# A change to a kernel

A Trainium2 kernel in raw Bass. Each change is traced through the code before it is run; then its result is given, and at the end why.

## The inputs

From the reference program:

~~~python
D_MODEL = 1024
BATCH = 1
SEQ = 256
DEPTH = 1
CHUNK = 64
N_META = 16
Q_BLOCK = 128
HEAD_DIM = 64
ROPE_DIM = HEAD_DIM // 4
ROPE_THETA = 500000.0
SB_HEADS = 8
DSA_HEADS = 8
KV_LATENT = 128
NOPE_DIM = HEAD_DIM - ROPE_DIM
IDX_HEADS = 8
IDX_DIM = 64
TOPK_MAX = 256
N_GROUPS = 4
EXP_PER_GROUP = 8
N_EXPERTS = N_GROUPS * EXP_PER_GROUP
TOP_E = 2
D_EXPERT = 512
EXPERT_BLOCK = 128
NORM_EPS = 1e-6
SB_W = SB_HEADS * HEAD_DIM
DSA_W = DSA_HEADS * HEAD_DIM
SPLITS = (SB_W, SB_W, SB_W, DSA_W, KV_LATENT, ROPE_DIM, IDX_HEADS * IDX_DIM, IDX_DIM, IDX_HEADS, D_MODEL, D_MODEL)
IN_WIDTH = 3 * SB_W + DSA_W + KV_LATENT + ROPE_DIM + IDX_HEADS * IDX_DIM + IDX_DIM + IDX_HEADS + 2 * D_MODEL
DEPTH_2 = 2
PAD = Q_BLOCK - N_META
N_A_LAYERS = DEPTH_2 // 2
N_B_LAYERS = DEPTH_2 - N_A_LAYERS
RMS_EPS = 1e-6
GN_EPS = 1e-5
ROPE_THETA_2 = 10000.0
MASK_VALUE = -1e30
RET_HEADS = 4
RET_QK_DIM = D_MODEL // RET_HEADS
RET_V_DIM = 2 * D_MODEL // RET_HEADS
MLA_HEADS = 8
def setup_inputs(seed=0):
    out = dict(first_inputs(seed))
    for name, value in second_inputs(seed + 1).items():
        if name != "x":
            out[name + "_2"] = value
    return out
def setup_inputs(seed=0):
    import zlib
    import numpy as np
    out = dict(_drawn_inputs(seed))
    spreads = {}
    factors = {'norm_ffn_g': 2.832,
     'b_group': 8.0,
     'b_router': 6.598,
     'norm_mix_g_2': 4.588,
     'norm_ffn_g_2': 4.977,
     'ret_gn_g_2': 8.0,
     'mla_norm_kv_g_2': 8.0,
     'mla_kv_a_norm_g_2': 8.0,
     'mla_q_a_norm_g_2': 8.0,
     'final_g_2': 2.786}
    for name, (base, spread) in spreads.items():
        noise = np.random.default_rng([zlib.crc32(name.encode()), seed]).standard_normal(out[name].shape)
        drawn = base * np.exp(spread * noise) if base else spread * noise
        out[name] = __import__('jax').numpy.asarray(drawn.astype(out[name].dtype))
    for name, factor in factors.items():
        out[name] = (out[name] * factor).astype(out[name].dtype)
    return out
~~~

## The kernel

This version passes the check below. Parts that the changes do not touch are left out, as marked.

~~~python
from contextlib import ExitStack
import numpy as np
import concourse.bass as bass
from concourse import mybir
F32 = mybir.dt.float32
F32R = mybir.dt.float32r
I32 = mybir.dt.int32
ALU = mybir.AluOpType
ACT = mybir.ActivationFunctionType
AX = mybir.AxisListType
P = 128
D = 1024
META = 16
SEQ = 256
T = META + SEQ
CHUNK = 64
KB = D // P
# ... lines 18 to 21 left out
NG, EPG = 4, 8
NE = NG * EPG
DE = 512
TOP_E = 2
WIN = 32
NT = SEQ // P
OVER = SEQ * TOP_E // WIN
ITEMS = NE + OVER
# ... lines 30 to 35 stand in the diff
BIG = 1e30
KEY_TILES = [(0, 128), (128, 112), (240, 32)]
KEY_COLS = [(0, 128), (128, 128), (240, 32)]
QRY_TILES = [(16, 144), (144, 272)]
# ... lines 40 to 43 left out
SLABS = ([("w_in_qa", 32), ("w_in_ka", 32), ("w_in_va", 32), ("w_in_qb", 32), ("w_in_misc", 32),
          ("w_in_qi", 32), ("w_in_ga", 32), ("w_in_ga", 32), ("w_in_gb", 32), ("w_in_gb", 32),
          ("w_up_a", 32), ("w_up_b", 32), ("w_o", 32), ("w_o", 32)]
         + [("ret_qk", 32)] * 4 + [("ret_v", 32)] * 4 + [("ret_gate", 32)] * 4 + [("ret_o", 32)] * 4
# ... lines 48 to 51 left out
FIRST_SLAB = {}
# ... lines 53 to 56 left out
MLA_KEYS = [144, T]
# ... lines 58 to 79 left out
UNIT0 = {}
FREED = []
# ... lines 82 to 84 left out
    UNIT0[_name] = len(FREED)
# ... lines 86 to 100 left out
def program(nc, a, out):
    base0 = 16512
    top = 229368
    def place(name, shape, offset, dt=F32):
        return nc.alloc_sbuf_tensor_at(name, [P] + shape, dt, offset=offset)
# ... lines 106 to 115 left out
    H, ident, ones, rot, cosw, sinw, gains, rs = fixed.values()
    R0 = at
    def raw(n):
        return RAWX if n == N_FIRST else RAW[n % 3]
    def wl_of(n):
        return WL[n % 2] if n < N_FIRST else WL[(n + 1) % 2]
    def region(name, shape, off, dt=F32):
        assert R0 + off + 4 * int(np.prod(shape)) <= top, (name, R0 + off + 4 * int(np.prod(shape)) - top)
        return place(name, shape, R0 + off, dt)
    B = 4 * T
    UH = region("UH", [KB, T], 0, F32R)
    UL = region("UL", [KB, T], 8 * B, F32R)
# ... lines 128 to 164 left out
    SMALL = region("SMALL", [96], 83584)
# ... lines 166 to 196 left out
    ro += -(-4 * (ITEMS + 1) // 32) * 32
    UMT = region("UMT", [KB, T], 55680)
    UMA = region("UMA", [T], 64384)
    RQ = region("RQ", [8, T], 17408)
# ... lines 201 to 207 stand in the diff
    ST = [region(f"ST{i}", [3, T], 3264 * i) for i in range(2)]
    RO = [region("RO_even", [4, T], 6528), region("RO_odd", [4, T], 17408)]
    RSQ = [region("RSQ_even", [4, T], 10880), region("RSQ_odd", [4, T], 26112)]
    GRS = region("GRS", [T], 15232)
    RHI = region("RHI", [16, T], 59392, F32R)
    RLO = [region(f"RLO{h}", [4, T], 34816 + 6144 * h, F32R) for h in range(RH)]
    G2 = region("G2", [KB, P], 43392)
    RS1 = region("RS1", [T], 47488)
    NACC1 = region("NACC1", [T], 48576)
    SQ3 = region("SQ3", [KB, T], 64384)
# ... lines 218 to 225 stand in the diff
    ACCQ = region("ACCQ", [T], 76544)
    RQS = region("RQS", [T], 82752)
    TH = region("TH", [FB, T], 17408, F32R)
    TL = region("TL", [FB, T], 41344, F32R)
# ... lines 230 to 255 left out
    with ExitStack() as ctx:
        def sem(name):
            return ctx.enter_context(nc.semaphore(name))
        PS = ctx.enter_context(nc.psum_tensor("PS", [P, 8, 512], F32))
        raw_full = [sem(f"raw_full{i}") for i in range(3)]
        lo_first = sem("lo_first")
        hi_done = sem("hi_done")
        lo_done = sem("lo_done")
        unit_done = sem("unit_done")
        freed = {"act": sem("freed_act"), "dve": sem("freed_dve")}
# ... lines 266 to 272 stand in the diff
        tt_mm, tt_done = sem("tt_mm"), sem("tt_done")
        sb_z, sb_l, sb_spm, sb_x, sb_e, sb_am, sb_y, sb_yh, sb_yd = (
            sem(x) for x in ("sb_z", "sb_l", "sb_spm", "sb_x", "sb_e", "sb_am", "sb_y", "sb_yh", "sb_yd"))
        ix_mm, ix_relu, ix_used, ix_neg = sem("ix_mm"), sem("ix_relu"), sem("ix_used"), sem("ix_neg")
        at_l, at_m, at_b, at_e, at_p, at_t, at_ca = (
            sem(x) for x in ("at_l", "at_m", "at_b", "at_e", "at_p", "at_t", "at_ca"))
        z_done, z_hi, z_lo = sem("z_done"), sem("z_hi"), sem("z_lo")
        rt_exp, rt_gd, rt_m = sem("rt_exp"), sem("rt_gd"), sem("rt_m")
        perm_done, tbl_done, ka_zero, diag_done = (
            sem(x) for x in ("perm_done", "tbl_done", "ka_zero", "diag_done"))
        xp_full = [sem(f"xp_full{i}") for i in range(6)]
        xd_done, xw_done, xh_done, xs_done, xt_done, xhid_done, xtr_done, xht_done, xy_done, xye_done, gt_done, xc_done = (
            sem(x) for x in ("xd_done", "xw_done", "xh_done", "xs_done", "xt_done", "xhid_done", "xtr_done",
                             "xht_done", "xy_done", "xye_done", "gt_done", "xc_done"))
        moe_hidden, moe_out, perm_half, dst_done, gt_half, slot_done = (
            sem(x) for x in ("moe_hidden", "moe_out", "perm_half", "dst_done", "gt_half", "slot_done"))
# ... lines 289 to 296 stand in the diff
        rlo_last = sem("rlo_last")
        hi_piece, lo_piece = sem("hi_piece"), sem("lo_piece")
        acc_done, rs_done, col_mm, col_done, msq_done, xm_done, g2_done, h_new, f_gate, gate_t, hg_done, out_done = (
            sem(x) for x in ("acc_done", "rs_done", "col_mm", "col_done", "msq_done", "xm_done", "g2_done",
                             "h_new", "f_gate", "gate_t", "hg_done", "out_done"))
        f_sig, f_hi, f_lo = (sem(x) for x in ("f_sig", "f_hi", "f_lo"))
        stored = sem("stored")
# ... lines 304 to 306 left out
        def gbank(g):
            return PS[:, g % 4, :]
        def sbank(s):
            return PS[:, 4 + s, :]
        @block.sync
        def _(sp):
            def load(dst, src, s):
                sp.dma_start(dst, src).then_inc(s, 16)
# ... lines 315 to 320 stand in the diff
            load(ones[:], a["c_ones"], norm_in)
            load(H[:, 4:8, :], a["h_first"][:, 4:8, :], h_in2)
            load(gains[:], a["gains"], norm_in)
            slab(0)
            load(ident[:], a["c_ident"], const_in)
            load(rot[:], a["rot_dsa"], const_in)
            load(cosw[:], a["cos_dsa"], const_in)
            load(sinw[:], a["sin_dsa"], const_in)
            for n in (1, 2):
                slab(n)
            load(SBM[:], a["sb_mask"], sb_in)
# ... lines 332 to 335 left out
            sp.wait_ge(unit_done, SLAB_UNITS[9])
# ... lines 337 to 341 left out
            sp.wait_ge(sb_yd, HEADS)
# ... lines 343 to 347 left out
            sp.wait_ge(unit_done, UNIT0["wo"])
            for name in ("RB", "DESC", "utri", "THR", "IOTA", "WRT", "EBASE", "SLOT"):
                load(small[name][:], a["m_" + name], moe_in)
            sp.wait_ge(lo_done, N_FIRST)
            expert(0, 0)
            load(XPT[2][:], a["w2"][0], xp_full[2])
            sp.wait_ge(freed["dve"], FREED[UNIT0["wo"] + 7][1])
# ... lines 355 to 359 left out
            load(sinw[:], a["sin_ret"], tab2_in)
            sp.wait_ge(nrm_done, 16)
            load(H[:, :, 0:META], a["meta2"], meta2_in)
            sp.wait_ge(tbl_done, 1)
            items = sp.value_load(TBL[0:1, ITEMS:ITEMS + 1], min_val=NE // 2, max_val=ITEMS // 2) * 2
            with sp.Fori(2, items, 2) as i:
                for s in range(2):
                    e = sp.value_load(TBL[0:1, bass.ds(i + s, 1)], min_val=0, max_val=NE - 1)
                    sp.wait_ge(xh_done, i + (s - 1))
                    expert(e, s)
                    sp.wait_ge(xy_done, i + (s - 1))
# ... lines 371 to 392 stand in the diff
            load(NEG2[:], a["neg"], mla_in)
            for n in range(FIRST_SLAB["kv_c"], len(SLABS)):
                slab(n)
            for half in range(2):
                k = slice(4 * half, 4 * half + 4)
                sp.wait_ge(out_done, 4 * (half + 1))
                load(out[:, k, :], OUT[:, k, META:], stored)
            sp.wait_ge(stored, 32)
        @block.tensor
        def _(pe):
            def bank_free(g):
                if g >= 4:
                    eng, count = FREED[g - 4]
                    pe.wait_ge(freed[eng], count)
            def product(g, n, at_, nk, xh, xl, ready={}, c0=0):
                bank_free(g)
                wh, wl = WH[n % 2], wl_of(n)
                for k in range(nk):
# ... lines 411 to 413 left out
                    for j, (w, x) in enumerate(((wh, xh), (wh, xl), (wl, xh))):
                        mm = pe.matmul(gbank(g)[:, c0:T], w[:, c:c + P], x(k)[:, c0:],
                                       start=(k == 0 and j == 0), stop=(k == nk - 1 and j == 2))
                mm.then_inc(unit_done, 1)
            def slab_ready(n):
                pe.wait_ge(lo_done, n + 1)
            def token_major(g, n, nk, width, col, xh, xl, t0):
                bank_free(g)
                for k in range(nk):
                    c = k * width + col
# ... lines 424 to 429 stand in the diff
                if n < P:
                    return pe.matmul(dst, src, ident[0:m, 0:m], start=first, stop=True, skip_group_check=True)
                return pe.matmul(dst, src, ident[0:m, 0:m], start=first, stop=True, is_transpose=True,
                                 skip_group_check=True)
            def norm_step(sq, k, nb, c0=0):
                summed[0] += 1
                pe.wait_ge(sq_done, summed[0])
                mm = pe.matmul(sbank(0)[:, c0:T], ones[:], sq[:, k, c0:], start=(k == 0), stop=(k == nb - 1))
# ... lines 438 to 442 left out
            def products_as_split(g, count, n, nk, xh, xl, parts, c0=0, before=lambda k: None):
# ... lines 444 to 446 left out
                for k in range(nk):
# ... lines 448 to 451 left out
                    for u in range(count):
                        c = (u * nk + k) * P
                        for j, (w, x) in enumerate(((wh, xh), (wh, xl), (wl, xh))):
                            mm = pe.matmul(gbank(g + u)[:, c0:T], w[:, c:c + P], x(k)[:, c0:],
                                           start=(k == 0 and j == 0), stop=(k == nk - 1 and j == 2))
                        if k == nk - 1:
                            mm.then_inc(unit_done, 1)
            def total(count, acc, bank, c0=0):
                pe.wait_ge(acc_done, count)
                pe.matmul(bank[:, c0:T], ones[:], acc[:, c0:], start=True, stop=True).then_inc(ssq_done, 1)
            def scale_columns(count):
                pe.wait_ge(rs_done, count)
# ... lines 464 to 469 stand in the diff
            U2 = (lambda k: U2H[:, k, :]), (lambda k: U2L[:, k, :])
            UT = (lambda k, t: UH[:, k, t:t + P]), (lambda k, t: UL[:, k, t:t + P])
            TOK3 = (0, 128, 144)
# ... lines 473 to 495 left out
            def rotate(j):
                t, b = ROT[j]
                pe.wait_ge(freed["act"], FREED[RAWS[j]][1])
# ... lines 499 to 516 left out
            def sb_scores(h, bank, first, last):
                for j, (c, q, w) in enumerate(SB_COLS):
                    k0 = KEY_TILES[j][0]
# ... lines 520 to 526 left out
            def sb_values(h):
# ... lines 528 to 531 left out
                for j, (c, q, w) in enumerate(SB_COLS):
                    m = KEY_TILES[j][1]
                    mm = pe.matmul(PS[r, h % 2, q:q + w], VA[0:m, j, HD * h:HD * h + HD],
                                   SB_A[h % 2][0:m, c:c + w], start=(j == 0), stop=(j == 2),
                                   skip_group_check=True)
                mm.then_inc(sb_y, 1)
            def index_products(i):
                t = i // 2
                q0, nk = QRY_TILES[t]
# ... lines 541 to 557 left out
            for h in range(HEADS):
# ... lines 559 to 564 left out
                for j, (c, q, w) in enumerate(SB_COLS):
# ... lines 566 to 569 left out
                    mm = pe.matmul(x[:, c:c + w], negu[:], spm[:, c:c + w], start=False, stop=(j == 2),
                                   skip_group_check=True)
# ... lines 572 to 589 left out
            def dsa_scores(i):
                h, t = DSA_STEPS[i]
                q0, nk = QRY_TILES[t]
# ... lines 593 to 610 left out
            def dsa_weighted(h):
# ... lines 612 to 616 left out
                pe.matmul(o[:, 0:P], CKVT[0:16, 1, :], pt[0:16, 2 * P:3 * P], start=False, stop=False,
                          skip_group_check=True)
                pe.matmul(o[:, P:2 * P], CKVT[0:112, 1, :], pt[0:112, 3 * P:4 * P], start=False, stop=False,
                          skip_group_check=True)
                pe.matmul(o[:, P:2 * P], CKVT[0:32, 2, :], pt[0:32, 4 * P:5 * P], start=False, stop=True,
                          skip_group_check=True).then_inc(unit_done, 1)
# ... lines 623 to 649 left out
            def routed(k):
# ... lines 651 to 653 left out
                for t in range(NT):
                    mm = pe.matmul(sbank(1)[:, 36 * t:36 * t + 36], UM[:, k, META + P * t:META + P * t + P],
                                   small["WRT"][:, k, :], start=(k == 0 and t == 0), stop=(k == KB - 1),
                                   skip_group_check=True)
# ... lines 658 to 678 left out
            for t in range(NT):
                q0 = META + P * t
# ... lines 681 to 698 left out
            for t in range(NT):
                c = slice(NE * t, NE * t + NE)
                for tt in range(t):
                    pe.matmul(sbank(3)[:, c], ones[:], MM[:, tt, :], start=False, stop=False,
                              skip_group_check=True)
                mm = pe.matmul(sbank(3)[:, c], utri[:], MM[:, t, :], start=(t == 0), stop=True,
                               skip_group_check=True)
            mm.then_inc(rank_done, 1)
            pe.wait_ge(rt_m, 2)
            pe.matmul(sbank(1)[:, 0:NE], CB[0:NE, :], utri[0:NE, 0:NE], start=True, stop=True,
                      skip_group_check=True)
            pe.matmul(sbank(1)[0:NE, NE:NE + 1], utri[0:NE, 0:NE], CC[0:NE, 1:2], start=False, stop=False,
                      skip_group_check=True)
            pe.matmul(sbank(1)[0:NE, NE:NE + 1], ident[0:NE, 0:NE], CC[0:NE, 1:2], start=False, stop=True,
                      skip_group_check=True).then_inc(rank_done, 1)
# ... lines 714 to 730 left out
            def rows():
# ... lines 732 to 736 left out
            def hidden(i, s, first=False):
                pe.wait_ge(xht_done, i + (s + 1))
                for half in range(2):
# ... lines 740 to 742 left out
                    for k in range(4):
                        for j in range(4):
                            mm = pe.matmul(PS[32 * j:32 * j + 32, 5 + s, 0:2 * P],
# ... lines 746 to 748 left out
                                           skip_group_check=True)
                mm.then_inc(xh_done, 1)
            def turned(i, s):
                pe.wait_ge(xhid_done, i + (s + 1))
                pe.matmul(PS[:, 5 + s, 2 * P:3 * P], HID[s][:], ident[:], start=True, stop=True,
                          skip_group_check=True).then_inc(xtr_done, 1)
# ... lines 755 to 809 left out
            def first_units(us, ks):
                wh, wl = WH[N_FIRST % 2], wl_of(N_FIRST)
                for k in ks:
                    pe.wait_ge(nhi_done, 8 + k + 1)
                    pe.wait_ge(nlo_done, 8 + k + 1)
                    for u in us:
# ... lines 816 to 824 left out
                        if k == KB - 1:
                            mm.then_inc(unit_done, 1)
# ... lines 827 to 849 left out
            for h in range(1, RH):
                slab_ready(n + h)
                for u in range(4):
                    product(UNIT0["rqk"] + 4 * h + u, n + h, 8 * u, KB, *U)
                if h == 1:
                    scale_columns(1)
# ... lines 856 to 863 stand in the diff
                    i = 3 * h + j
# ... lines 865 to 872 stand in the diff
                slab_ready(n + h)
                if h == 3:
                    pe.wait_ge(rqk_done, 8)
                    ret_scores(0)
# ... lines 877 to 879 left out
            def ret_out(k0, k1):
                g, n = UNIT0["rwo"], FIRST_SLAB["ret_o"]
                if k0 == 0:
# ... lines 883 to 885 left out
                for k in range(k0, k1):
# ... lines 887 to 891 left out
                    for u in range(2):
                        c = (16 * u + k) * P
                        for j, (w, x) in enumerate(((WH[n % 2], RHI[:, k, :]), (WH[n % 2], RLO[k // 4][:, k % 4, :]),
# ... lines 895 to 897 left out
                        if k == 15:
                            mm.then_inc(unit_done, 1)
            def ret_values(h):
                pe.wait_ge(st_done, 3 * (h + 1))
# ... lines 902 to 908 stand in the diff
                    mm.then_inc(unit_done, 1)
            def ret_squares(h):
                pe.wait_ge(rsum_done, h + 1)
                if h:
                    pe.wait_ge(gvar, h)
                for v in range(2):
                    mm = pe.matmul(sbank(3)[:, 0:T], ones[:], RSQ[h % 2][:, v, :], start=(v == 0), stop=(v == 1))
# ... lines 916 to 1018 left out
            def mla_scores(i):
                h, t = MLA_STEPS[i]
                q0, nk = META + P * t, MLA_KEYS[t]
# ... lines 1022 to 1040 left out
            def mla_weighted(h):
# ... lines 1042 to 1050 left out
                pe.matmul(o[:, 0:P], VM[0:16, 1, c], pt[0:16, 2 * P:3 * P], start=False, stop=False,
                          skip_group_check=True)
                pe.matmul(o[:, P:2 * P], VM[0:112, 1, c], pt[0:112, 3 * P:4 * P], start=False, stop=False,
                          skip_group_check=True)
                pe.matmul(o[:, P:2 * P], VM[0:32, 2, c], pt[0:32, 4 * P:5 * P], start=False, stop=True,
                          skip_group_check=True).then_inc(unit_done, 1)
# ... lines 1057 to 1102 left out
        def _(act):
# ... lines 1104 to 1114 left out
            def read_out(g, dst, func=ACT.Copy, rows=slice(0, P), cols=slice(0, T), **kw):
                act.wait_ge(unit_done, g + 1)
                act.activation(dst, gbank(g)[rows, cols], func, **kw).then_inc(freed["act"], 1)
# ... lines 1118 to 1231 left out
            def dsa_exps(i):
                nk = QRY_TILES[DSA_STEPS[i][1]][1]
                act.wait_ge(at_b, i + 1)
                act.activation(PR[i % 2][:, 0:nk], PR[i % 2][:, 0:nk], ACT.Exp, scale=HD ** -0.5,
                               bias=SMALL[:, 2 + i % 2:3 + i % 2],
                               accum_out=SMALL[:, 4 + i % 2:5 + i % 2]).then_inc(at_e, 1)
# ... lines 1238 to 1275 left out
            for t in range(NT):
                for half in range(2):
                    c = slice(512 * half, 512 * half + 512)
                    read_out(UNIT0["utok"] + 2 * t + half, UTOK[:, t, c], cols=slice(0, 512),
                             scale=small["RSC"][:, t:t + 1])
# ... lines 1281 to 1296 left out
            act.activation(MSQ[:], H[:, :, 0:META], ACT.Square).then_inc(msq_done, 1)
            def gate(i, s):
                act.wait_ge(xh_done, i + (s + 1))
                act.activation(SG[s][:], PS[:, 5 + s, 0:P], ACT.Sigmoid).then_inc(xs_done, 1)
            def turned(i, s):
                act.wait_ge(xtr_done, i + (s + 1))
                act.activation(HT[s][:], PS[:, 5 + s, 2 * P:3 * P], ACT.Copy).then_inc(xht_done, 1)
            def outputs(i, s):
                act.wait_ge(xy_done, i + (s + 1))
                act.wait_ge(xc_done, i + (s + 1))
                act.activation(YS[s][:], PS[:, 7, 0:2 * P], ACT.Copy).then_inc(xye_done, 1)
# ... lines 1308 to 1326 left out
            act.wait_ge(xm_done, 2)
            act.activation(UH[:, :, 0:META], XM[:], ACT.Copy)
            for m in range(KB):
                act.wait_ge(moe_out, m + 1)
                act.activation(UH[:, m, META:], H[:, m, META:], ACT.Copy, scale=GFG[:, m:m + 1]).then_inc(nhi_done, 1)
                act.activation(SQ3[:, m, META:], H[:, m, META:], ACT.Square).then_inc(sq_done, 1)
                if m in (0, 2, 3):
                    hi_part(N_FIRST, 1 + max(0, m - 1))
            hi(N_FIRST + 1)
            std()
            n = FIRST_SLAB["ret_qk"]
# ... lines 1338 to 1355 stand in the diff
                    j = 4 * s + u
                    act.wait_ge(freed["dve"], FREED[UNIT0["gate"] + j][1])
                    if j == 0:
                        act.wait_ge(rqk_done, 8)
                    if j >= 2:
                        act.wait_ge(gate_t, j - 1)
                    act.activation(GSIG[j % 2][:], GATE[:, j, :], ACT.Sigmoid).then_inc(gsig_done, 1)
                hi(n + 2 * RH + s + 2)
            def ret_read(h):
# ... lines 1365 to 1367 left out
                for v in range(4):
                    g = UNIT0["ro"] + 4 * h + v
                    act.wait_ge(unit_done, g + 1)
# ... lines 1371 to 1373 left out
            for h in range(RH):
# ... lines 1375 to 1378 left out
                for v in range(4):
                    act.wait_ge(rn_done, 4 * h + v + 1)
                    act.activation(RHI[:, 4 * h + v, :], RSQ[h % 2][:, v, :], ACT.Copy).then_inc(rhi_done, 1)
            n = FIRST_SLAB["ret_o"]
            for s in range(4):
                for u in range(2):
                    m = 2 * s + u
                    act.wait_ge(freed["dve"], FREED[UNIT0["rwo"] + m][1])
# ... lines 1387 to 1390 left out
            def ffn(layer, c0=0):
# ... lines 1392 to 1395 left out
                def high_hidden(p):
                    act.wait_ge(freed["dve"], FREED[UNIT0[f"up{layer}"] + 2 * p + 1][1])
                    act.activation(hidden_tiles(layer, p)[0][:, c0:], FU[p % 2][:, c0:], ACT.Copy).then_inc(f_hi, 1)
                for p in range(FB):
                    act.wait_ge(freed["dve"], FREED[UNIT0[f"up{layer}"] + 2 * p][1])
# ... lines 1401 to 1419 left out
            def latent(g, k, hi_tile, gain, c):
                act.wait_ge(unit_done, g + 1)
# ... lines 1422 to 1426 left out
            hi(FIRST_SLAB["kv_c"] + 2)
# ... lines 1428 to 1430 left out
            for u in range(3):
                latent(UNIT0["qar"] + u, 3 + u, CQH, "qa", late)
            std()
# ... lines 1434 to 1440 stand in the diff
                    read_out(g, VM[:, j, c], cols=slice(0, 512), scale=RCOL[:, j:j + 1])
                else:
                    read_out(g, VM[0:32, j, c], rows=slice(96, P), cols=slice(0, 512), scale=RCOL[96:P, j:j + 1])
# ... lines 1444 to 1449 left out
            def mla_exps(i):
                nk = MLA_KEYS[MLA_STEPS[i][1]]
                act.wait_ge(at_b, base + i + 1)
                act.activation(PR2[i % 2][:, 0:nk], PR2[i % 2][:, 0:nk], ACT.Exp, scale=(P + HD) ** -0.5,
                               bias=SMALL2[:, 2 + i % 2:3 + i % 2],
                               accum_out=SMALL2[:, 4 + i % 2:5 + i % 2]).then_inc(at_e, 1)
            mla_exps(0)
            for i, (h, t) in enumerate(MLA_STEPS):
# ... lines 1458 to 1460 left out
                if t == 0 and h >= 2:
                    act.wait_ge(unit_done, UNIT0[f"om{h - 2}"] + 1)
                b, pt = sbank(2 + i % 2), PT2[h % 2]
                if t == 0:
                    act.activation(pt[:, 0:P], b[:, 0:P], ACT.Copy)
                    act.activation(pt[0:16, 2 * P:3 * P], b[0:16, P:2 * P], ACT.Copy).then_inc(at_ca, 1)
                else:
                    act.activation(pt[:, 0:4 * P].rearrange("p (j q) -> p j q", j=2)[:, :, P:2 * P],
                                   b[:, 0:2 * P].rearrange("p (j q) -> p j q", j=2), ACT.Copy)
                    act.activation(pt[0:32, 4 * P:5 * P], b[0:32, 2 * P:3 * P], ACT.Copy).then_inc(at_ca, 1)
# ... lines 1471 to 1475 left out
            for s in range(2):
                for u in range(4):
                    m = 4 * s + u
                    act.wait_ge(freed["dve"], FREED[UNIT0["mo"] + m][1])
# ... lines 1480 to 1494 left out
        def _(dve):
# ... lines 1496 to 1695 left out
            LG, RSC = q["LG"], q["RSC"]
# ... lines 1697 to 1707 left out
            lg, le = LG[:, :, 0:NG], LG[:, :, NG:NG + NE]
# ... lines 1709 to 1835 left out
            for m in range(8):
                dve.tensor_tensor(H[:, m, META:], gbank(m // 2)[:, SEQ * (m % 2):SEQ * (m % 2) + SEQ],
                                  H[:, m, META:], ALU.add).then_inc(moe_out, 1)
            dve.wait_ge(moe_out, 8)
# ... lines 1840 to 1860 left out
            for h in range(RH):
                for p in range(2):
                    g = UNIT0["rqk"] + 4 * h + 2 * p
                    b = g % 4
                    dve.wait_ge(unit_done, g + 2)
# ... lines 1866 to 1868 left out
                    freeing(dve.tensor_tensor(R2[:], pair, bc(sinw[:].unsqueeze(1), [P, 2, T]), ALU.mult), 2)
                    dve.wait_ge(freed["dve"], FREED[g + 1][1])
                    dve.tensor_tensor(dst_[:, 2 * h, :], R1[:, 0, :], R2[:, 1, :], ALU.subtract)
                    dve.tensor_tensor(dst_[:, 2 * h + 1, :], R2[:, 0, :], R1[:, 1, :], ALU.add)\
                        .then_inc(rqk_done, 1)
                    dve.wait_ge(rqk_done, 2 * h + p + 1)
                lo(n + h + 2)
            scale_of(D, RS1, 2, EPS, META)
            for k in range(KB):
                c = GAINS["final"] + k
                dve.scalar_tensor_tensor(out=H[:, k, META:], in0=H[:, k, META:], scalar=gains[:, c:c + 1],
# ... lines 1880 to 1889 stand in the diff
                c = GAINS["gn"] + j
                dve.scalar_tensor_tensor(out=GATE[:, j, :], in0=GATE[:, j, :], scalar=gains[:, c:c + 1],
                                         in1=GSIG[j % 2][:], op0=ALU.mult, op1=ALU.mult).then_inc(gate_t, 1)
            for s in range(4):
                for u in range(4):
                    j = 4 * s + u
                    g = UNIT0["gate"] + j
                    dve.wait_ge(unit_done, g + 1)
                    freeing(dve.tensor_tensor(GATE[:, j, :], gbank(g)[:, 0:T], rs[:], ALU.mult))
                    if j:
# ... lines 1900 to 1921 stand in the diff
                rsq = RSQ[h % 2]
                dve.wait_ge(rsq_done, 4 * h + 4)
                dve.tensor_tensor(rsq[:, 0:2, :], rsq[:, 0:2, :], rsq[:, 2:4, :], ALU.add).then_inc(rsum_done, 1)
                dve.wait_ge(freed["act"], FREED[UNIT0["ro"] + 4 * h + 3][1])
# ... lines 1926 to 1928 left out
                dve.tensor_scalar(GRS[:], sbank(3)[:, 0:T], 1.0 / RV, GN_EPS * RV * RV, ALU.mult, ALU.add).then_inc(gvar, 1)
# ... lines 1930 to 1940 left out
            for s in range(4):
                for u in range(2):
                    m = 2 * s + u
                    add_to_h(UNIT0["rwo"] + m, m)
                    if m:
                        dve.wait_ge(nhi_done, 16 + m)
                        remainder(UL[:, m - 1, :], H[:, m - 1, :], UH[:, m - 1, :], "ffn0", m - 1).then_inc(nlo_done, 1)
# ... lines 1948 to 1950 left out
            remainder(UL[:, 7, :], H[:, 7, :], UH[:, 7, :], "ffn0", 7).then_inc(nlo_done, 1)
            def ffn(layer, c0=0):
# ... lines 1953 to 1956 left out
                for p in range(FB):
                    g = UNIT0[f"up{layer}"] + 2 * p
                    ft, fu = FT[p % 2][:, c0:], FU[p % 2][:, c0:]
                    dve.wait_ge(unit_done, g + 1)
# ... lines 1961 to 2088 left out
        def _(pool):
# ... lines 2090 to 2117 left out
            pool.tensor_tensor(GFG[:], gains[:, c:c + KB], gains[:, c2:c2 + KB], ALU.mult).then_inc(xm_done, 1)
            pool.tensor_tensor(XM[:], H[:, :, 0:META], gains[:, c2:c2 + KB].unsqueeze(2).broadcast_to([P, KB, META]),
                               ALU.mult).then_inc(xm_done, 1)
            taken = [0]
            def accumulate(dst, src, nb, first=None, c0=0):
                for m in range(nb):
# ... lines 2124 to 2127 left out
                    if m > 1 or (m == 1 and first is not None):
                        pool.wait_ge(acc_done, taken[0] - 1)
                    left = (src(0) if m == 1 else dst[:]) if first is None else (first if m == 0 else dst[:])
                    pool.tensor_tensor(dst[:, c0:], left[:, c0:], src(m)[:, c0:], ALU.add)\
# ... lines 2132 to 2138 stand in the diff
                pool.tensor_tensor(RLO[h][:, v, :], RSQ[h % 2][:, v, :], RHI[:, k, :].bitcast(F32), ALU.subtract)\
                    .then_inc(rlo_done, 1)
            def ffn(layer, c0=0):
                for p in range(FB):
# ... lines 2143 to 2161 left out
def constants():
    f4 = np.float32
    pos = np.arange(T)
    chunk = np.where(pos < META, 0, 1 + (pos - META) // CHUNK)
# ... lines 2166 to 2192 left out
    inv = f4(1.0) / (f4(10000.0) ** (np.arange(0, 64, 2, dtype=f4) / f4(64)))
    c["cos_mla"], c["sin_mla"] = angles(inv, r % 32)
    m = np.zeros((P, SBW), f4)
    for (col, q, w), (k0, mk) in zip(SB_COLS, KEY_TILES):
        m[0:mk, col:col + w] = (k0 + np.arange(mk))[:, None] < (q + np.arange(w))[None, :]
    c["sb_mask"] = m
    adm = np.zeros((P, 2, T), f4)
    for t, (q0, nk) in enumerate(QRY_TILES):
        adm[:, t, :] = chunk[None, :] <= chunk[q0:q0 + P, None]
    c["adm"] = adm
    c["bound"] = np.where(adm > 0, 3e38, -3e38).astype(f4)
# ... lines 2204 to 2215 stand in the diff
    first = WIN * np.arange(NE, dtype=f4)
    c["m_EBASE"] = np.broadcast_to(np.stack([first, WIN * (NE - 1) - first]), (P, 2, NE)).copy()
    c["m_SLOT"] = (np.arange(P) % WIN).astype(f4)[:, None]
    c["m_DESC"] = np.broadcast_to(np.concatenate([np.arange(NG, 0, -1), np.arange(NE, 0, -1)]).astype(f4),
# ... lines 2220 to 2227 left out
def layout(x):
# ... lines 2229 to 2241 left out
    zeros = lambda n: np.zeros((D, n), w.dtype)
# ... lines 2243 to 2298 left out
~~~

## The check

Each version is built for the chip and then run in the instruction-level simulator with its race detector on. The run must end, and the outputs must be finite and agree with the reference within bounds. A version can fail by a data race, a semaphore race, a deadlock, NaN or inf, wrong values, a read of memory that it has not written, or a refusal by the build. The simulator fills memory that was never written with NaN and refuses most reads of bytes that still belong to an earlier tile.

## Change 1, to the kernel above

~~~diff
--- before.py
+++ after.py
@@ -30,6 +30,8 @@
 RH = 4
 RV = 512
 RET_FROM = (0, 80, 208)
+DEC_AT = (0, 272, 464)
+DECW = 528
 FB = 22
 EPS = 1e-6
 GN_EPS = 1e-5
@@ -201,7 +203,7 @@
     RK = region("RK", [8, T], 26112)
     RVV = [region(f"RV{h}", [3, RV], 34816 + 6144 * h) for h in range(RH)]
     GATE = region("GATE", [16, T], 59392)
-    DEC = [region(f"DEC{i}", [3, T], 76800 + 3264 * i) for i in range(2)]
+    DEC = [region(f"DEC{i}", [DECW], 76800 + 4 * DECW * i) for i in range(3)]
     R1 = region("R1", [2, T], 76800)
     R2 = region("R2", [2, T], 78976)
     GSIG = [region(f"GSIG{i}", [T], 81152 + B * i) for i in range(2)]
@@ -218,8 +220,10 @@
     MSQ = region("MSQ", [KB, META], 73088)
     XM = region("XM", [KB, META], 73600)
     GFG = region("GFG", [KB], 74112)
-    RCOL = region("RCOL", [3], 83872)
+    XT = region("XT", [KB, 32], 59392)
+    RCOL = region("RCOL", [4], 83872)
     VSUM = region("VSUM", [12], 83904)
+    RKE = [place(f"RKE{i}", [2, P], base0 + 114688 + 4 * (KB * T + 3 * P + T * i)) for i in range(2)]
     NSQ = region("NSQ", [2, T], 77632)
     NACC = region("NACC", [T], 79808)
     ACC = region("ACC", [T], 80896)
@@ -266,7 +270,7 @@
         act_step, dve_step, pool_step = sem("act_step"), sem("dve_step"), sem("pool_step")
         const_in, norm_in, h_in, h_in2, sb_in, dsa_in, moe_in, tab2_in, meta2_in, mla_in = (
             sem(x) for x in ("const_in", "norm_in", "h_in", "h_in2", "sb_in", "dsa_in", "moe_in", "tab2_in", "meta2_in", "mla_in"))
-        dec_in = [sem("dec_in0"), sem("dec_in1")]
+        dec_in = [sem(f"dec_in{i}") for i in range(3)]
         sq_done, ssq_done, var_done, std_done, nrm_done, nhi_done, nlo_done = (
             sem(x) for x in ("sq_done", "ssq_done", "var_done", "std_done", "nrm_done", "nhi_done", "nlo_done"))
         rot_mm, rot_free, rot_done = sem("rot_mm"), sem("rot_free"), sem("rot_done")
@@ -289,8 +293,9 @@
         rank_done, rank_free, rows_done, rows_read, xd_half, xw_half = (
             sem(x) for x in ("rank_done", "rank_free", "rows_done", "rows_read", "xd_half", "xw_half"))
         sq_first = sem("sq_first")
+        xt_done = sem("tail_done")
         gsig_done = sem("gsig_done")
-        rqk_done = sem("rqk_done")
+        rqk_done, rke_done = sem("rqk_done"), sem("rke_done")
         st_mm, st_done, vc_done, gr_done, rsum_done, rsq_done, gv_mm, gvar, gstd, rn_done, rhi_done, rlo_done = (
             sem(x) for x in ("st_mm", "st_done", "vc_done", "gr_done", "rsum_done", "rsq_done", "gv_mm",
                              "gvar", "gstd", "rn_done", "rhi_done", "rlo_done"))
@@ -315,6 +320,8 @@
             def slab(n):
                 if n >= 3:
                     sp.wait_ge(lo_done, n - 2)
+                if FIRST_SLAB["ret_v"] <= n - 3 < FIRST_SLAB["ret_gate"]:
+                    sp.wait_ge(unit_done, UNIT0["rv"] + 3 * (n - 3 - FIRST_SLAB["ret_v"]) + 1)
                 name, blocks = SLABS[n]
                 load(raw(n)[:, 0:blocks * P], a[name][n - FIRST_SLAB[name]], raw_full[n % 3])
             load(H[:, 0:4, :], a["h_first"][:, 0:4, :], h_in)
@@ -371,22 +378,20 @@
                     load(XPT[3 * s + 2][:], a["w2"][e], xp_full[3 * s + 2])
             sp.wait_ge(moe_hidden, 1)
             def decay(h):
-                load(DEC[h % 2][:], a["decay"][h], dec_in[h % 2])
+                load(DEC[h % 3][:], a["decay"][h], dec_in[h % 3])
             for n in range(N_FIRST + 1, FIRST_SLAB["ret_gate"] + 1):
                 slab(n)
             sp.wait_ge(rqk_done, 8)
             decay(0)
+            decay(1)
             ahead = FIRST_SLAB["ret_o"] + 2
             for n in range(FIRST_SLAB["ret_gate"] + 1, ahead):
                 slab(n)
             sp.wait_ge(gate_t, 16)
-            decay(1)
-            for n in range(ahead, ahead + 3):
-                slab(n)
-            for h in range(2, RH):
-                sp.wait_ge(st_done, 3 * (h - 1))
-                decay(h)
-            for n in range(ahead + 3, FIRST_SLAB["kv_c"]):
+            decay(2)
+            sp.wait_ge(st_done, 3)
+            decay(3)
+            for n in range(ahead, FIRST_SLAB["kv_c"]):
                 slab(n)
             load(cosw[:], a["cos_mla"], mla_in)
             load(sinw[:], a["sin_mla"], mla_in)
@@ -424,6 +429,13 @@
                     for j, (x, w) in enumerate(((xh, WH[n % 2]), (xl, WH[n % 2]), (xh, wl_of(n)))):
                         mm = pe.matmul(gbank(g)[:, 0:512], x(k, t0), w[:, c:c + 512],
                                        start=(k == 0 and j == 0), stop=(k == nk - 1 and j == 2))
+                mm.then_inc(unit_done, 1)
+            def token_tail(g, n):
+                bank_free(g)
+                for k in range(KB):
+                    j = k % 4
+                    mm = pe.matmul(PS[32 * j:32 * j + 32, g % 4, 0:512], XT[:, k, :], raw(n)[:, 512 * k:512 * k + 512],
+                                   start=(k < 4), stop=(k >= 4), skip_group_check=True)
                 mm.then_inc(unit_done, 1)
             summed = [0]
             def turn(dst, src, m, n, first):
@@ -464,6 +476,9 @@
                 for j, t0 in enumerate(TOK3):
                     mm = pe.matmul(sbank(3)[:, j:j + 1], rs[0:1, t0:t0 + P], ones[0:1, 0:1], start=(j == 0), stop=True,
                                    skip_group_check=True)
+                for j in range(4):
+                    mm = pe.matmul(PS[32 * j:32 * j + 32, 7, 3:4], rs[0:1, 240:272], ones[0:1, 0:1], start=False,
+                                   stop=True, skip_group_check=True)
                 mm.then_inc(col_mm, 1)
             U = (lambda k: UH[:, k, :]), (lambda k: UL[:, k, :])
             U1 = (lambda k: U1H[:, k, :]), (lambda k: U1L[:, k, :])
@@ -856,8 +871,11 @@
             n = FIRST_SLAB["ret_v"]
             for h in range(RH):
                 slab_ready(n + h)
-                for j, t0 in enumerate(TOK3):
-                    token_major(UNIT0["rv"] + 3 * h + j, n + h, KB, 512, 0, *UT, t0)
+                if h == 0:
+                    pe.wait_ge(xt_done, 1)
+                token_tail(UNIT0["rv"] + 3 * h, n + h)
+                for j, t0 in enumerate(TOK3[:2]):
+                    token_major(UNIT0["rv"] + 3 * h + 1 + j, n + h, KB, 512, 0, *UT, t0)
             n = FIRST_SLAB["ret_gate"]
             def ret_scores(h):
                 for j, (c, mk) in enumerate(KEY_COLS):
@@ -865,8 +883,11 @@
                     if i >= 3:
                         pe.wait_ge(st_done, i - 2)
                     q0 = RET_FROM[j]
+                    if j == 2:
+                        pe.wait_ge(rke_done, h + 1)
                     for b in range(2):
-                        mm = pe.matmul(sbank(i % 3)[0:mk, q0:T], RK[:, 2 * h + b, c:c + mk], RQ[:, 2 * h + b, q0:],
+                        keys = RKE[h % 2][:, b, :] if j == 2 else RK[:, 2 * h + b, c:c + mk]
+                        mm = pe.matmul(sbank(i % 3)[:, q0:T], keys, RQ[:, 2 * h + b, q0:],
                                        start=(b == 0), stop=(b == 1))
                     mm.then_inc(st_mm, 1)
             for h in range(4):
@@ -902,7 +923,7 @@
                 for v in range(4):
                     g = UNIT0["ro"] + 4 * h + v
                     bank_free(g)
-                    for j, (k0, mk) in enumerate(KEY_TILES):
+                    for j, mk in enumerate((P, 112, P)):
                         q0 = RET_FROM[j]
                         mm = pe.matmul(gbank(g)[:, q0:T], RVV[h][0:mk, j, v * P:(v + 1) * P],
                                        ST[h % 2][0:mk, j, q0:], start=(j == 0), stop=(j == 2), skip_group_check=True)
@@ -1338,18 +1359,13 @@
             for h in range(RH):
                 hi(n + h + 2)
             act.wait_ge(col_mm, 1)
-            act.activation(RCOL[:], sbank(3)[:, 0:3], ACT.Copy).then_inc(col_done, 1)
+            act.activation(RCOL[:], sbank(3)[:, 0:4], ACT.Copy).then_inc(col_done, 1)
             act.wait_ge(col_done, 1)
             std(RS1, META)
             for h in range(RH):
-                for j in range(3):
-                    if j < 2:
-                        read_out(UNIT0["rv"] + 3 * h + j, RVV[h][:, j, :], cols=slice(0, 512), scale=RCOL[:, j:j + 1],
-                                 accum_out=VSUM[:, 3 * h + j:3 * h + j + 1])
-                    else:
-                        read_out(UNIT0["rv"] + 3 * h + j, RVV[h][0:32, j, :], rows=slice(96, P),
-                                 cols=slice(0, 512), scale=RCOL[96:P, j:j + 1],
-                                 accum_out=VSUM[0:32, 3 * h + j:3 * h + j + 1])
+                for u, (j, c) in enumerate(((2, 3), (0, 0), (1, 1))):
+                    read_out(UNIT0["rv"] + 3 * h + u, RVV[h][:, j, :], cols=slice(0, 512), scale=RCOL[:, c:c + 1],
+                             accum_out=VSUM[:, 3 * h + j:3 * h + j + 1])
                 hi(n + RH + h + 2)
             for s in range(4):
                 for u in range(4):
@@ -1434,7 +1450,7 @@
             hi(FIRST_SLAB["q_r"])
             std(RQS, META)
             act.wait_ge(col_mm, 2)
-            act.activation(RCOL[:], sbank(3)[:, 0:3], ACT.Copy).then_inc(col_done, 1)
+            act.activation(RCOL[:], sbank(3)[:, 0:4], ACT.Copy).then_inc(col_done, 1)
             act.wait_ge(col_done, 2)
             def values(g, j, c):
                 if j < 2:
@@ -1880,10 +1896,9 @@
                                          in1=RS1[:, META:], op0=ALU.mult, op1=ALU.mult).then_inc(nrm_done, 1)
             for h in range(RH):
                 lo(n + RH + h + 2)
-                for j in range(3):
-                    r = slice(0, (P, P, 32)[j])
-                    dve.wait_ge(freed["act"], FREED[UNIT0["rv"] + 3 * h + j][1])
-                    dve.tensor_scalar(RVV[h][r, j, :], RVV[h][r, j, :], float(RV), VSUM[r, 3 * h + j:3 * h + j + 1],
+                for u, j in enumerate((2, 0, 1)):
+                    dve.wait_ge(freed["act"], FREED[UNIT0["rv"] + 3 * h + u][1])
+                    dve.tensor_scalar(RVV[h][:, j, :], RVV[h][:, j, :], float(RV), VSUM[:, 3 * h + j:3 * h + j + 1],
                                       ALU.mult, ALU.subtract).then_inc(vc_done, 1)
             def silu(j):
                 dve.wait_ge(gsig_done, j + 1)
@@ -1900,22 +1915,23 @@
                         silu(j - 1)
                 if s < 3:
                     lo(n + 2 * RH + s + 2)
-            silu(15)
-            dve.wait_ge(gate_t, 16)
             def weigh(h):
-                dve.wait_ge(dec_in[h % 2], 16 * (h // 2 + 1))
+                dve.wait_ge(dec_in[h % 3], 16 * (h // 3 + 1))
                 if h >= 2:
                     dve.wait_ge(unit_done, UNIT0["ro"] + 4 * (h - 1))
-                for j, (k0, mk) in enumerate(KEY_COLS):
+                for j, mk in enumerate((P, P, P)):
                     i = 3 * h + j
                     dve.wait_ge(st_mm, i + 1)
                     q0 = RET_FROM[j]
-                    dve.tensor_tensor(ST[h % 2][0:mk, j, q0:], sbank(i % 3)[0:mk, q0:T], DEC[h % 2][0:mk, j, q0:],
-                                      ALU.mult).then_inc(st_done, 1)
+                    dec = DEC[h % 3][0:mk, DEC_AT[j]:DEC_AT[j] + T - q0]
+                    dve.tensor_tensor(ST[h % 2][0:mk, j, q0:], sbank(i % 3)[0:mk, q0:T], dec, ALU.mult)\
+                        .then_inc(st_done, 1)
             dve.wait_ge(unit_done, UNIT0["gate"] + 16)
             weigh(0)
+            silu(15)
+            dve.wait_ge(gate_t, 16)
+            weigh(1)
             lo(n + 2 * RH + 5)
-            weigh(1)
             for h in range(RH):
                 if h + 2 < RH:
                     weigh(h + 2)
@@ -2132,7 +2148,19 @@
                         .then_inc(acc_done, 2 if m == 1 and first is None else 1)
             def ring(m):
                 return NSQ[:, m % 2, :]
+            pool.wait_ge(xm_done, 2)
+            pool.wait_ge(moe_out, 8)
+            pool.tensor_tensor(XT[:], H[:, :, 240:272], GFG[:].unsqueeze(2).broadcast_to([P, KB, 32]), ALU.mult)\
+                .then_inc(xt_done, 1)
             accumulate(NACC1, lambda m: SQ3[:, m, :], 8, None, META)
+            for h in range(RH):
+                if h < 2:
+                    pool.wait_ge(rqk_done, 8)
+                else:
+                    pool.wait_ge(st_mm, 3 * (h - 1))
+                pool.tensor_copy(RKE[h % 2][:].rearrange("p b (j c) -> p b j c", j=4),
+                                 RK[:, 2 * h:2 * h + 2, 240:272].unsqueeze(2).broadcast_to([P, 2, 4, 32]))\
+                    .then_inc(rke_done, 1)
             for k in range(4 * (RH - 1)):
                 h, v = k // 4, k % 4
                 pool.wait_ge(rhi_done, k + 1)
@@ -2204,12 +2232,14 @@
     late = chunk[META:].reshape(2, P)
     c["neg"] = np.concatenate([np.where(chunk[None, 0:n] <= late[t][:, None], 0.0, -BIG)
                                for t, n in enumerate(MLA_KEYS)], axis=1).astype(f4)
-    dec = np.zeros((RH, P, 3, T), f4)
+    dec = np.zeros((RH, P, DECW), f4)
     for h in range(RH):
         lg = np.log1p(-(2.0 ** (-5.0 - h)))
         for t, (k0, mk) in enumerate(KEY_TILES):
-            k = (k0 + np.arange(mk))[:, None]
-            dec[h, 0:mk, t, :] = np.where(chunk[k] <= chunk[None, :], np.exp(lg * np.abs(k - pos[None, :])), 0) / 16.0
+            k, q = (k0 + np.arange(P) % (32 if t == 2 else P))[:, None], pos[None, RET_FROM[t]:]
+            k, mk = np.minimum(k, T - 1), P
+            dec[h, 0:mk, DEC_AT[t]:DEC_AT[t] + T - RET_FROM[t]] = \
+                np.where(chunk[k] <= chunk[q], np.exp(lg * np.abs(k - q)), 0) / 16.0
     c["decay"] = dec
     c["m_IOTA"] = np.broadcast_to(np.arange(2 * WIN, dtype=f4), (P, 2 * WIN)).copy()
     c["m_THR"] = np.broadcast_to(WIN * np.arange(1, 8, dtype=f4), (P, 7)).copy()
~~~

### Trace

1. The hunks in order.
- `DEC_AT`, `DECW` are new. `DEC` becomes three tiles of 528 words at 76800.
- `XT` is added at 59392. `RCOL` grows to 4 columns. `RKE` is two tiles placed inside the fixed area.
- `dec_in` becomes three semaphores. `rke_done` is new, and `xt_done` now names a new semaphore, `tail_done`.
- `slab(n)` gets a `unit_done` wait for the `ret_v` slabs. The decay loads are reordered.
- `token_tail` is new, and `scale_columns` makes four more matmuls into bank 7.
- The value loop does tail, 0, 128. `ret_scores` uses `RKE` for j=2. `ret_values` uses 128 rows for j=2.
- ACT reads four `RCOL` columns and full-row `RVV`. DVE centres `RVV` in the order 2, 0, 1. `weigh`, `silu(15)` and `lo` are reordered.
- Pool makes `XT` and `RKE`. The `decay` constant is repacked.

2. Algebra of the tail. `token_tail` puts k=0..7 on quadrant k%4, so rows 32j..32j+31 hold the partial sum of k=j and k=j+4 for tokens 240..271. Row 32j+c of `RKE` scores is key 240+c, from the broadcast over four copies. The product over 128 rows is then the score times the sum of four partials, which is the full value. Centring `RV*v - sum(v)` is linear, so it holds for partials. `XT = H*GFG` equals what ACT writes to `UH` before rounding.

3. PSUM flags in `token_tail`. `start=(k<4)`: each quadrant gets one start, then one accumulation. The Trainium skill's PSUM page says first_mm clears only the bank on the quadrants written, so k=1 does not clear quadrant 0. M=32 outputs at 32j match the existing `hidden`. Output width 512 fp32 is one bank.

4. `scale_columns`. The first matmul, j=0 over 128 rows with start, clears bank 7 on all four quadrants. Column 3 then has clear bits, so `start=False` overwrites. `rs[0:1, 240:272]` gives 32 rows per quadrant, with the token order of the tail. Both calls write column 3 before ACT reads 0:4, and `then_inc` is on the last matmul. `RCOL` ends at 83888, under `VSUM` at 83904.

5. Raw slab lifetime. The tail reads `raw(n)` on PE, which earlier only the split engines did. Does slab n+3 overwrite it? For n-3 = `ret_v`+h the wait is `UNIT0["rv"] + 3h + 1`, and the tail of h is unit `rv+3h`, the first of its three. h=0: count rv+1; h=3: rv+10. Exact. `n - 3 < ret_gate` covers all four slabs. Block offset 512*k matches width 512, col 0 in `token_major`.

6. Does that wait deadlock? SP issues through `ret_gate`, which needs the tail of `ret_v`+1. That tail needs slab `ret_v`+1, `lo` at DVE h=3 of the rotary loop, freed banks and `xt_done`. None needs a later slab. Later, slab `ret_gate`+2 waits for the tail of `ret_v`+3, also loaded already. Decays 0 and 1 sit between, after `rqk_done` 8, which needs only the qk slabs and the first `ret_v` slab, all loaded already.

7. `DEC` addresses. 2112 bytes each: 76800..78912, 78912..81024, 81024..83136. `R1`/`R2` span 76800..81152 and are dead at `rqk_done` 8; `GSIG0` begins at 81152, so DEC0 and DEC1 miss it. DEC2 hits both `GSIG` tiles, and `decay(2)` waits for `gate_t` 16. `decay(3)` reuses DEC0 after `st_done` 3, the end of `weigh(0)`; its wait is 16*(3//3+1)=32. Closed.

8. Repacked constant. Widths are 272, 192, 64, total 528. `weigh` slices `DEC_AT[j]` with T-q0: the same. t=1 now fills keys 128..255; rows 112..127 are not read by `ret_values`. t=2 gives 240 + r%32, at most 271. The dropped queries are the masked ones: key 240 has chunk 4, which begins at 208. `pos` is an integer array, so `chunk[q]` indexes.

9. `RKE` place. Offset is 8704+1536 past base0+114688, that is after H and three 128-word tiles. By the order `H, ident, ones, rot, cosw, sinw` it falls on `cosw` and, 1088 on, `sinw`; 1024 bytes fit in each. The lines forming `at` are left out, but the arithmetic matches that order. Rotary tables are last read before `rqk_done` 8. Pool waits for that. The next `cosw` load follows all slabs before `kv_c`, which include the feed-forward units after retention, and those loads wait on `lo_done`.

10. `RKE` reuse. h=2 waits `st_mm` 3, h=3 waits `st_mm` 6: the matching readers have finished. PE waits `rke_done` h+1. `RK` rows 4..7 begin at 30464, exactly the end of `RSQ_odd`, so the late copies read live keys. Rows 2,3 are copied before the j=2 products of `scores(1)` run, ahead of any `RSQ_odd` write. Pool's later RLO loop needs `rhi_done`; the h=3 copy needs only `scores(1)`, so there is no cycle.

11. DVE order. `weigh(0)` comes before `silu(15)`: it needs DEC0, `st_mm` 3 and gate units. `st_mm` 3 needs `rke_done` 1. ACT's sigmoid 15 needs `gate_t` 14, given by `silu(13)`. `weigh(1)` precedes `lo(n+13)`, slab `ret_o`+1. PE's order after the gate loop is left out; the scores of h=1 do not use that slab.

12. `XT` hazards. H is later rescaled in place by DVE for columns META on. That rescale needs RS1, from `NACC1`, whose accumulation Pool issues after XT; its completions follow on the FIFO queue, and the instruction's semaphore counts all eight cores. `GFG` is awaited through `xm_done` 2, and H through `moe_out` 8. GATE at 59392 is written after `unit_done` gate+1, after every tail. XT also lies within `UMT` (55680..64384), an expert-phase tile; its readers and `RAWX`'s address are left out.

13. `RVV` full-row tail. `RVV[1]` j=2 at 45056..47104 meets G2, whose bytes j=0,1 also overlapped on all rows. RVV[2] j=0 meets RS1; slab `ret_v`+2's `lo` follows DVE's H rescale. Closed. ACT and DVE take the units in the same order as PE: 2, 0, 1 with u=0,1,2.

14. Operand legality. Pool touches only SBUF; the `RKE` copy has four dimensions with the partition. PE takes fp32 `XT`, with `raw` filled by plain loads; its declared dtype is left out.

15. Forecast: no fault is found. The riskiest access is PE's new read of `raw(n)` against the reload, closed by `sp.wait_ge(unit_done, UNIT0["rv"] + 3 * (n - 3 - FIRST_SLAB["ret_v"]) + 1)`. What remains is the unseen neighbours of `XT`. The version should pass.

Verdict before the run: it passes the check (chance of passing: 77 in 100).

### Result

The version passed the check. It also gave the right result on a Trainium2 chip.

## Why change 1 passed

A near version failed with a data race:

~~~text
RaceCondition: Single-core race (core 0)
READ(GFG_213) without proper synchronization with prior op WRITE(GFG_213) which is Pool instruction #38, but this READ is only synchronized with Pool instructions through #36.
Prior Instruction I-12652 :  PL TensorTensor wait:S[meta2_in]>=16 out=[dt.float32@GFG_213_set:[[8, 128], [1, 8]]] in=[dt.float32@gains_69_set+16:[[98, 128], [1, 8]], dt.float32@gains_69_set+24:[[98, 128], [1, 8]]] op=AluOpType.mult  update:S[xm_done]++1
[cut]
~~~

From that version to this one:

~~~diff
--- before.py
+++ after.py
@@ -2149,4 +2149,5 @@
             def ring(m):
                 return NSQ[:, m % 2, :]
+            pool.wait_ge(xm_done, 2)
             pool.wait_ge(moe_out, 8)
             pool.tensor_tensor(XT[:], H[:, :, 240:272], GFG[:].unsqueeze(2).broadcast_to([P, KB, 32]), ALU.mult)\
~~~

The easiest place to break is Pool reading `GFG` for `XT`. Pool wrote it itself with `pool.tensor_tensor(GFG[:], ...).then_inc(xm_done, 1)`, followed by the `XM` write with its own increment. The added `pool.wait_ge(xm_done, 2)` is met only when both have completed. The near version lacks exactly that line and keeps `pool.wait_ge(moe_out, 8)`, a DVE semaphore. Its message shows a read of `GFG_213` unordered with Pool instruction #38, the `TensorTensor` that updates `xm_done`, and synchronised with Pool only through #36. The reader is not named; likely it is the `XT` product, the one printed Pool instruction after the removed wait that reads `GFG`.

The deciding rule is the checker's, from the message: program order on Pool does not order a read after a write there. The Trainium skill's GPSIMD page gives the chip's form, a core reading partitions that a different core wrote. Both operands here appear to cover all partitions from the same start, so each core would read its own bytes. Harm on a chip is therefore doubtful, and not run. ACT's read of `GFG` had its own `act.wait_ge(xm_done, 2)`, which does not hold Pool back.

The trace in hindsight. The forecast was right. Step 12 decided it: "`GFG` is awaited through `xm_done` 2". It did not say that the write is Pool's own, and step 15 ranked the `raw(n)` read as riskier.

Step 13 is false in "whose bytes j=0,1 also overlapped on all rows". `RVV[1]` j=0 spans 40960..43008 and ends before `G2` at 43392; only j=1, 43008..45056, overlapped it.

Steps 9, 11, 12, 13 and 14 rested partly on left-out lines: the order of the fixed tiles, PE's order after the gate loop, readers of `UMT`, uses of `G2`, and the dtype of `raw`. The pass settles these for the simulator, and the chip's right result supports them there.

To carry over. When a change adds a Pool instruction that reads a tile an earlier Pool instruction wrote, check for a wait on Pool that covers that write, or an explicit drain; a wait on another engine's semaphore need not cover it.
